# A change to a kernel

A Trainium2 kernel in Tile for eight cores. Each change is traced through the code before it is run; then its result is given, and at the end why.

## The inputs

From the reference program:

~~~python
D_MODEL = 2048
BATCH = 1
SEQ = 256
DEPTH = 1
N_MEM = 256
CONV_WIDTH = D_MODEL // 2
CONV_K = 3
HG_HEADS = 8
HG_KEY_DIM = 128
HG_VAL_DIM = D_MODEL // 2 // HG_HEADS
HG_FWIDTH = HG_HEADS * HG_KEY_DIM
HG_VWIDTH = HG_HEADS * HG_VAL_DIM
HG_CHUNK = 64
LOG_TINY = 1e-30
MEM_HEADS = 4
MEM_HEAD_DIM = D_MODEL // 2 // MEM_HEADS
MEM_WIDTH = MEM_HEADS * MEM_HEAD_DIM
BRANCH_WIDTH = D_MODEL // 2
N_BRANCH = 3
FFN_DIM = 256 * (-(-8 * D_MODEL // (3 * 256)))
RMS_EPS = 1e-6
IN_SPLITS = [CONV_WIDTH, CONV_WIDTH, CONV_WIDTH,
             HG_FWIDTH, HG_FWIDTH, HG_VWIDTH, HG_VWIDTH,
             MEM_WIDTH,
             D_MODEL, D_MODEL, D_MODEL]
N_IN = sum(IN_SPLITS)
kernel_name = 'hybrid_conv_hgrn2_memxattn_block'
_drawn_inputs = setup_float32
def setup_float32(seed: int = 0) -> dict:
    key = jax.random.key(0)
    ks = jax.random.split(key, 20)
    def nrm(k, shape, scale):
        return jax.random.normal(k, shape, jnp.float32) * scale
    def gain(k):
        return 1.0 + nrm(k, (DEPTH, D_MODEL), 0.02)
    return {
        'x': nrm(ks[0], (BATCH, SEQ, D_MODEL), 1.0),
        'mem': nrm(ks[1], (BATCH, N_MEM, D_MODEL), 1.0),
        'w_in': nrm(ks[2], (DEPTH, D_MODEL, N_IN), D_MODEL ** -0.5),
        'conv_mix_w': nrm(ks[3], (DEPTH, CONV_K, CONV_WIDTH), CONV_K ** -0.5),
        'hg_lower_bounds': nrm(ks[4], (DEPTH, HG_FWIDTH), 0.1),
        'hg_norm_w': 1.0 + nrm(ks[5], (DEPTH, HG_VWIDTH), 0.02),
        'w_mem_kv': nrm(ks[6], (DEPTH, D_MODEL, 2 * MEM_WIDTH), D_MODEL ** -0.5),
        'w_branch': nrm(ks[7], (DEPTH, N_BRANCH, BRANCH_WIDTH, D_MODEL), BRANCH_WIDTH ** -0.5),
        'w_out': nrm(ks[8], (DEPTH, D_MODEL, D_MODEL), D_MODEL ** -0.5),
        'norm_mix_pre': gain(ks[9]),
        'norm_mix_post': gain(ks[10]),
        'norm_mem': gain(ks[11]),
        'norm_ffn_pre': gain(ks[12]),
        'norm_ffn_post': gain(ks[13]),
        'w_ffn_up': nrm(ks[14], (DEPTH, D_MODEL, 2 * FFN_DIM), D_MODEL ** -0.5),
        'conv_ffn_w': nrm(ks[15], (DEPTH, CONV_K, FFN_DIM), CONV_K ** -0.5),
        'conv_ffn_b': nrm(ks[16], (DEPTH, FFN_DIM), 0.01),
        'w_ffn_down': nrm(ks[17], (DEPTH, FFN_DIM, D_MODEL), FFN_DIM ** -0.5),
    }
def setup_float32(seed=0):
    import zlib
    import numpy as np
    out = dict(_drawn_inputs(seed))
    spreads = {}
    factors = {'hg_norm_w': 27.154,
     'norm_mix_post': 3.478,
     'norm_mem': 8.0,
     'norm_ffn_pre': 3.504,
     'norm_ffn_post': 16.631,
     'conv_ffn_b': 24.296}
    for name, (base, spread) in spreads.items():
        noise = np.random.default_rng([zlib.crc32(name.encode()), seed]).standard_normal(out[name].shape)
        drawn = base * np.exp(spread * noise) if base else spread * noise
        out[name] = __import__('jax').numpy.asarray(drawn.astype(out[name].dtype))
    for name, factor in factors.items():
        out[name] = (out[name] * factor).astype(out[name].dtype)
    return out
def setup_inputs():
    return {k: jnp.asarray(v).astype(jnp.bfloat16) for k, v in setup_float32(0).items()}
~~~

## The kernel

This version passes the check below.

~~~python
import numpy as np
import concourse.bass as bass
from concourse import mybir
from concourse.libnrt import CoreAddress, get_dma_mask_from_physical
F32 = mybir.dt.float32
BF = mybir.dt.bfloat16
I8 = mybir.dt.int8
ACTF = mybir.ActivationFunctionType
ALU = mybir.AluOpType
AX = mybir.AxisListType
ALL = ("core_a", "core_b", "hbm")
GROUPS = [list(range(8))]
EPS = 1e-6
TINY = 1e-30
LN2 = 0.6931471805599453
def input_shard_spec():
    return {
        "mem": (None, ALL, None),
        "conv_mix_w": (None, None, ALL),
        "hg_lower_bounds": (None, ALL),
        "hg_norm_w": (None, ALL),
        "w_branch": (None, None, None, ALL),
        "w_out": (None, ALL, None),
        "conv_ffn_w": (None, None, ALL),
        "conv_ffn_b": (None, ALL),
        "w_ffn_down": (None, ALL, None),
    }
def kernel(tc, ins, outs):
    nc = tc.nc
    V, S, PE, GP, SP = nc.vector, nc.scalar, nc.tensor, nc.gpsimd, nc.sync
    out = outs[0]
    pid = SP.snap(SP.partition_id())
    hd = SP.snap(pid // 2)
    parity = SP.snap(pid % 2)
    w_in = ins["w_in"][0]
    w_mkv = ins["w_mem_kv"][0]
    w_up = ins["w_ffn_up"][0]
    w_br = ins["w_branch"][0]
    w_out = ins["w_out"][0]
    w_dn = ins["w_ffn_down"][0]
    import contextlib
    with contextlib.ExitStack() as st:
        cp = st.enter_context(tc.sbuf_pool(name="cp", bufs=1))
        wp = st.enter_context(tc.sbuf_pool(name="wp", bufs=9))
        xp = st.enter_context(tc.sbuf_pool(name="xp", bufs=2))
        tp = st.enter_context(tc.sbuf_pool(name="tp", bufs=1))
        t2 = st.enter_context(tc.sbuf_pool(name="t2", bufs=2))
        pp = st.enter_context(tc.psum_pool(name="pp", bufs=4))
        st.enter_context(tc.manual_schedule(engines={mybir.EngineType.PE, mybir.EngineType.Activation, mybir.EngineType.DVE}))
        ring = [0]
        def ps(shape, dt=F32):
            if ring[0] is not None:
                ring[0] = 1 - ring[0]
            return pp.tile(shape, dt, name="ps", tag="pd" if ring[0] else "ps")
        def big(shape, dt, nm):
            return tp.tile(shape, dt, name=nm, tag="rr", bufs=3)
        warm = cp.tile([128, 512], BF, name="warm")
        V.memset(warm[:], 0.0)
        def keep_warm(n, w=512):
            p = ps([128, 512])
            for _ in range(n):
                PE.matmul(p[:, 0:w], lhsT=warm[:, 0:128], rhs=warm[:, 0:w], start=True, stop=True)
        keep_warm(8)
        idones = cp.tile([128, 256], BF, name="idones")
        ident, ones = idones[:, 0:128], idones[:, 128:256]
        def select(ap, pattern, base, mult, op=ALU.is_ge):
            GP.affine_select(out=ap, in_=ap, pattern=pattern, compare_op=op, fill=0.0, base=base, channel_multiplier=mult)
        GP.memset(ident, 1.0)
        select(ident, [[-1, 128]], 0, 1, ALU.is_equal)
        GP.memset(ones, 1.0 / 128)
        stgA = cp.tile([16, 128], BF, name="stgA")
        S.dma_start(out=stgA[:], in_=ins["norm_mix_pre"][0].rearrange("(k p) -> k p", p=128))
        stf = cp.tile([64, 128], BF, name="stf")
        V.memset(stf[:], 0.0)
        cw, cbias = ins["conv_ffn_w"][0], ins["conv_ffn_b"]
        for i, c0 in enumerate((0, 128, 256, 448, 576)):
            S.dma_start(out=stf[3 * i:3 * i + 3, :], in_=cw[:, c0:c0 + 128])
        S.dma_start(out=stf[15:18, 0:64], in_=cw[:, 384:448])
        S.dma_start(out=stf[18:21, :], in_=cbias[0, 0:384].rearrange("(k p) -> k p", p=128))
        S.dma_start(out=stf[21:23, :], in_=cbias[0, 448:704].rearrange("(k p) -> k p", p=128))
        S.dma_start(out=stf[23:24, 0:64], in_=cbias[0:1, 384:448])
        S.preload_act_table_set("natural_log_exp_and_others")
        blk = cp.tile([128, 2, 128], F32, name="blk")
        masks = cp.tile([128, 7, 128], I8, name="masks")
        stg = cp.tile([64, 128], BF, name="stg")
        fo = tp.tile([128, 2, 256], F32, name="fo", tag="fo")
        sc = tp.tile([128, 2, 128], BF, name="sc")
        u = tp.tile([128, 258], F32, name="u")
        GP.memset(stg[:], 0.0)
        GP.dma_start(out=stg[16:32, :], in_=ins["norm_mem"][0].rearrange("(k p) -> k p", p=128))
        GP.dma_start(out=stg[35:36, :], in_=ins["hg_lower_bounds"][:, :])
        GP.dma_start(out=stg[32:35, :], in_=ins["conv_mix_w"][0])
        GP.dma_start(out=stg[36:37, :], in_=ins["hg_norm_w"][:, :])
        GP.memset(fo[:], 1.0)
        GP.memset(sc[:], 0.0)
        GP.memset(u[:, 0:2], 0.0)
        GP.memset(blk[:], 1.0 / 2048)
        for i, n in enumerate((4, 8)):
            v = blk[:, i, :].rearrange("p (n w) -> p n w", w=n)
            select(v, [[-n, 128 // n], [0, n]], 0, 1)
            select(v, [[n, 128 // n], [0, n]], n - 1, -1)
        GP.memset(masks[:], 0.0)
        for l, w in enumerate((64, 32, 16, 8, 4, 2)):
            v = masks[:, l, :].rearrange("p (n h w) -> p n h w", h=2, w=w)[:, :, 1, :]
            GP.memset(v, 1.0)
            select(v, [[-2 * w, 64 // w], [0, w]], 0, 1)
            select(v, [[2 * w, 64 // w], [0, w]], w - 1, -1)
        GP.memset(masks[:, 6, :], 1.0)
        v = masks[:, 6, :].rearrange("p (n w) -> p n w", w=2)
        select(v, [[-2, 64], [0, 2]], 0, 1)
        select(v, [[2, 64], [1, 2]], 0, -1)
        def cvec(val, nm):
            t = cp.tile([128, 1], F32, name=nm)
            V.memset(t[:], val)
            return t
        epst, two50, ln50, mhalf = cvec(EPS, "epst"), cvec(2.0 ** -50, "two50"), cvec(-50.0 * LN2, "ln50"), cvec(-0.5, "mhalf")
        zero = cvec(0.0, "zero")
        onesf = cp.tile([128, 128], F32, name="onesf")
        V.memset(onesf[:], 1.0)
        bulk = []
        ready = {}
        def load(dst, src, after=None, depth=2, last=True):
            i = SP.dma_start(out=dst, in_=src)
            if after is not None:
                tc.add_manual_dep(i.ins, after.ins.name,
                                  mybir.DependencyInfo(mybir.DependencyClass.Sync, mybir.DependencyReason.DATA),
                                  reason="behind an exchange")
            if len(bulk) >= 7:
                tc.add_manual_dep(i.ins, bulk[-depth].ins.name,
                                  mybir.DependencyInfo(mybir.DependencyClass.Sync, mybir.DependencyReason.DATA),
                                  reason="few bulk loads in flight")
            if last:
                bulk.append(i)
        def chunk(name):
            return wp.tile([128, 16, 256], BF, name=name, tag="w")
        def cols(name, src, off, after=(None, None)):
            t = chunk(name)
            r = src[:, bass.ds(off, 256)].rearrange("(k p) n -> p k n", p=128)
            for h in range(2):
                load(t[:, 8 * h:8 * h + 8, :], r[:, 8 * h:8 * h + 8, :], after[h])
            return t
        xin = xp.tile([128, 2, 2048], BF, name="xin", tag="x8")
        memo = tp.tile([128, 512], BF, name="memo", tag="m1")
        for t in range(2):
            for h in range(2):
                load(xin[:, t, 1024 * h:1024 * h + 1024], ins["x"][0, 128 * t:128 * t + 128, 1024 * h:1024 * h + 1024])
        wP1 = cols("wP1", w_in, hd * 256 + parity * 1024 + 4096)
        SP.dma_start(out=memo[:], in_=ins["mem"][0].rearrange("t (q c) -> (t q) c", q=4))
        wP2 = cols("wP2", w_in, hd * 256 + parity * 3072 + 3072)
        wP5 = cols("wP5", w_in, hd * 256 + parity * 1024 + 1024)
        wP4 = cols("wP4", w_in, (1 - parity) * 7168 + hd * 256)
        rF = cp.tile([128, 256], F32, name="rF")
        rI = cp.tile([128, 256], F32, name="rI")
        rQ, rG, rV, rCB, rCC, rCV = [cp.tile([128, 256], BF, name="r" + n) for n in ("Q", "G", "V", "CB", "CC", "CV")]
        kT = cp.tile([128, 2, 256], BF, name="kT")
        kR = tp.tile([128, 2, 256], BF, name="kR", tag="m3")
        vA, vB = [tp.tile([128, 256], BF, name=n, tag=g) for n, g in (("vA", "ym"), ("vB", "yb"))]
        qT = cp.tile([128, 2, 256], BF, name="qT")
        yr = [cp.tile([128, 8, 256], BF, name="yr%d" % b) for b in range(3)]
        mixr = [cp.tile([128, 8, 256], BF, name="mixr%d" % t) for t in range(2)]
        h2r = [cp.tile([128, 8, 16, 16], BF, name="h2r%d" % t) for t in range(2)]
        mT = xp.tile([128, 8, 8, 32], BF, name="mT", tag="x8")
        hold = tc.collective(replica_groups=GROUPS, sems=14, shared_outs=[
            t[:] for t in [mT, rF, rI, rQ, rG, vA, vB, rCB, rCC, rCV, kR, qT] + yr + mixr + h2r])
        cc = hold.__enter__()
        def pair_send(slot, sends, arrive, count=32):
            sem = cc.sems[slot]
            for arm in tc.SwitchCoreId([mybir.EngineType.Pool], n=128):
                phys = arm.pa.phys
                for dst, src, j in sends(phys % 2):
                    to = CoreAddress.from_physical(phys - phys % 2 + j)
                    cc.remote_dma(dst, src, remote_sem=sem, pid=to.pnc, routing_id=to.rid,
                                  dma_engine_mask=get_dma_mask_from_physical(phys, phys - phys % 2 + j))
            cc.wait_inc(sem, count, acquire=[t for t in arrive])
        def halves(e, even, odd):
            return lambda par: [((odd if par else even)[:], e[:, j, :], j) for j in range(2)]
        junk = big([128, 2048], BF, "junk")
        def trans(src, dst, gain, h, t, eng):
            pt = ps([128, 8, 128], BF)
            for k in range(8):
                kk = 8 * h + k
                PE.transpose(pt[:, k, :], src[:, t, 128 * kk:128 * (kk + 1)], ident)
            nv = {V: 8, S: 0, None: 4}[eng]
            if nv:
                V.tensor_tensor(dst[:, 8 * h:8 * h + nv, 128 * t:128 * (t + 1)], pt[:, 0:nv, :],
                                gain[:, 8 * h:8 * h + nv].unsqueeze(2).to_broadcast([128, nv, 128]), ALU.mult)
            for k in range(nv, 8):
                kk = 8 * h + k
                S.activation(dst[:, kk, 128 * t:128 * (t + 1)], pt[:, k, :], ACTF.Copy, scale=gain[:, kk:kk + 1])
        pstA = ps([128, 16], BF)
        PE.transpose(pstA[:], stgA[:], ident[0:16, 0:16])
        gx = cp.tile([128, 16], F32, name="gx")
        V.tensor_copy(gx[:], pstA[:])
        hT = tp.tile([128, 16, 256], BF, name="hT", tag="hT")
        ssx = cp.tile([128, 2], F32, name="ssx")
        ssm = cp.tile([128, 1], F32, name="ssm")
        rm = cp.tile([128, 1], F32, name="rm")
        trans(xin, hT, gx, 0, 0, V)
        trans(xin, hT, gx, 1, 0, S)
        trans(xin, hT, gx, 0, 1, V)
        trans(xin, hT, gx, 1, 1, None)
        keep_warm(4)
        S.activation(junk[:], xin[:, 0, :], ACTF.Square, accum_out=ssx[:, 0:1])
        junkv = big([128, 2048], BF, "junkv")
        V.scalar_tensor_tensor(junkv[:], xin[:, 1, :], 1.0, xin[:, 1, :], ALU.mult, ALU.mult, accum_out=ssx[:, 1:2])
        def proj2(w, rhs, between=None):
            p = ps([128, 2, 256])
            for c in range(2):
                for k in range(16):
                    PE.matmul(p[:, c, :], lhsT=w[:, k, 128 * c:128 * c + 128], rhs=rhs(k), start=(k == 0), stop=(k == 15))
                if between is not None and c == 0:
                    between()
            return p
        def xk(k):
            return hT[:, k, :]
        par = cp.tile([128, 64], F32, name="par")
        gm = par[:, 16:32]
        rt = cp.tile([128, 2], F32, name="rt")
        dg = tp.tile([128, 2, 128], F32, name="dg")
        mnb = tp.tile([128, 512], BF, name="mnb", tag="m2")
        def stats():
            pst = ps([128, 64], BF)
            PE.transpose(pst[:], stg[:], ident[0:64, 0:64])
            S.activation(rt[:], ssx[:], ACTF.Ln, bias=epst[:], scale=1.0 / 2048)
            S.activation(rt[:], rt[:], ACTF.Exp, scale=-0.5)
            for t in range(2):
                V.tensor_scalar(dg[:, t, :], ident, rt[:, t:t + 1], None, ALU.mult)
            V.tensor_copy(par[:], pst[:])
        def mem_stats():
            prm = ps([128, 1])
            PE.matmul(prm[:], lhsT=blk[:, 0, :], rhs=ssm[:], start=True, stop=True)
            S.activation(rm[:], prm[:], ACTF.Ln, bias=epst[:])
            S.activation(rm[:], rm[:], ACTF.Exp, scale=-0.5)
            V.tensor_scalar(mnb[:], memo[:], rm[:], None, ALU.mult)
        def mem_part():
            pmt = ps([128, 4, 128], BF)
            for k in range(4):
                PE.transpose(pmt[:, k, :], mnb[:, 128 * k:128 * k + 128], ident)
            ms8 = big([128, 8, 256], BF, "ms8")
            ms = ms8[:, 0:2, :].rearrange("p j (k t) -> p (j k) t", k=8)
            for k in range(4):
                V.tensor_tensor(ms.rearrange("p (q k) t -> p k t q", q=4)[:, k, :, :],
                                pmt[:].rearrange("p k (t q) -> p k t q", q=4)[:, k, :, :],
                                gm.rearrange("p (q k) -> p k q", q=4)[:, k, :].unsqueeze(1).to_broadcast([128, 32, 4]),
                                ALU.mult)
            ready["ms"] = V.tensor_copy(ms8[:, 2:8, :].rearrange("p (h j) f -> p h (j f)", j=2),
                                        ms8[:, 0:2, :].rearrange("p j f -> p (j f)").unsqueeze(1).to_broadcast([128, 3, 512]))
            n_ = cc.remote_dma_broadcast_einops(
                mT[:].rearrange("p r k t -> p r (k t)"), ms8[:].rearrange("p s f -> p (s f)"),
                remote_sem=cc.sems[12], rearrange="R p (S f) -> S p R f", sizes=dict(S=8, f=256))
            cc.wait_inc(cc.sems[12], n_, acquire=[mT[:]])
        p1 = proj2(wP1, xk, stats)
        def scaled(p, dt):
            e = big([128, 2, 256], dt, "e") if dt == F32 else t2.tile([128, 2, 256], dt, name="e")
            ready["e"] = V.tensor_tensor(e[:], p[:], Rx[:].unsqueeze(1).to_broadcast([128, 2, 256]), ALU.mult)
            return e
        pr = ps([128, 256])
        PE.matmul(pr[:], lhsT=onesf[:], rhs=dg[:].rearrange("p a b -> p (a b)"), start=True, stop=True)
        Rx = cp.tile([128, 256], F32, name="Rx")
        S.copy(Rx[:], pr[:])
        e1 = scaled(p1, F32)
        S.activation(junk[:, 0:512], memo[:], ACTF.Square, accum_out=ssm[:])
        pair_send(0, halves(e1, rF, rI), [rF[:], rI[:]])
        lb = cp.tile([128, 8], F32, name="lb")
        V.tensor_tensor(lb[:, 0:1], par[:, 35:36], par[:, 35:36], ALU.subtract)
        S.activation(lb[:, 1:2], lb[:, 0:1], ACTF.Exp)
        V.reciprocal(lb[:, 2:3], lb[:, 1:2])
        V.tensor_tensor(lb[:, 3:4], lb[:, 1:2], lb[:, 2:3], ALU.mult)
        V.tensor_tensor(lb[:, 4:5], lb[:, 3:4], lb[:, 3:4], ALU.subtract)
        V.tensor_scalar(lb[:, 4:5], lb[:, 4:5], 0.0, 1.0, ALU.max, ALU.min)
        V.tensor_scalar(lb[:, 5:6], lb[:, 4:5], TINY, None, ALU.add)
        V.tensor_scalar(lb[:, 6:7], lb[:, 4:5], -1.0, 1.0, ALU.mult, ALU.add)
        V.tensor_tensor(lb[:, 7:8], lb[:, 5:6], lb[:, 6:7], ALU.add)
        p2 = proj2(wP2, xk, mem_stats)
        e2 = scaled(p2, BF)
        pair_send(1, halves(e2, rQ, rG), [rQ[:], rG[:]])
        ready2 = ready["e"]
        def t1(nm, shape=(128, 256), dt=F32):
            return tp.tile(list(shape), dt, name=nm, tag=nm)
        def silu_a(z):
            zc = t2.tile([128, 256], F32, name="zc", tag="f1", bufs=4)
            V.tensor_scalar(zc[:], z, -40.0, None, ALU.max)
            S.activation(zc[:], zc[:], ACTF.Exp, scale=-1.0)
            S.activation(zc[:], zc[:], ACTF.Ln, bias=1.0)
            S.activation(zc[:], zc[:], ACTF.Exp, scale=-1.0)
            return zc
        ef, Lf, l2, sg, kt, lf, bt = [t1(n) for n in ("ef", "Lf", "l2", "sg", "kt", "lf", "bt")]
        V.tensor_scalar(ef[:], rF[:], -75.0, None, ALU.max)
        S.activation(ef[:], ef[:], ACTF.Exp, scale=-1.0)
        S.activation(Lf[:], ef[:], ACTF.Ln, bias=two50[:], scale=2.0 ** -50)
        S.activation(l2[:], ef[:], ACTF.Ln, bias=lb[:, 7:8], scale=lb[:, 5:6])
        mem_part()
        wP3 = chunk("wP3")
        for h, dep in enumerate((ready2, ready["ms"])):
            load(wP3[:, 8 * h:8 * h + 8, :],
                 w_mkv[bass.ds(parity * 1024, 1024), bass.ds(hd * 256 + 1024 * h, 256)].rearrange("(k p) n -> p k n", p=128), dep)
        wG = [cols("wG0", w_in, pid * 256 + 8192)]
        wG.append(cols("wG1", w_in, pid * 256 + 8192 + 2048))
        wG.append(cols("wG2", w_in, pid * 256 + 8192 + 4096))
        wBr = []
        for b in range(3):
            t = chunk("wBr%d" % b) if b != 1 else wBr[0]
            o = 8 if b == 1 else 0
            load(t[:, o:o + 8, :], w_br[b].rearrange("(k p) n -> p k n", p=128))
            wBr.append(t)
        wO = chunk("wO")
        wOv = wO[:].rearrange("p a b -> p (a b)").rearrange("p (k n) -> p k n", k=2)
        for h in range(2):
            c = slice(1024 * h, 1024 * h + 1024)
            load(wOv[:, :, c], w_out[:, c].rearrange("(k p) n -> p k n", p=128))
        p5 = proj2(wP5, xk)
        V.scalar_tensor_tensor(lf[:], l2[:], -50.0 * LN2, Lf[:], ALU.add, ALU.subtract)
        for c in range(2):
            s = slice(128 * c, 128 * c + 128)
            V.tensor_tensor_scan(bt[:, s], lf[:, s], zero[:].to_broadcast([128, 128]), 0.0, ALU.add, ALU.add)
        S.activation(sg[:], Lf[:], ACTF.Exp, bias=ln50[:], scale=-1.0)
        odd = lf[:].rearrange("p (n h) -> p n h", h=2)[:, :, 1]
        fov = fo[:].rearrange("p a (n h) -> p a n h", h=2)
        S.activation(fov[:, 0, :, 1], odd, ACTF.Exp)
        S.activation(fov[:, 1, :, 1], odd, ACTF.Exp, scale=-1.0)
        X = tp.tile([128, 7, 256], F32, name="X", tag="X")
        G = tp.tile([128, 7, 256], BF, name="G", tag="G")
        def decay(l, w):
            nb = 128 // w
            bv = bt[:].rearrange("p (n h w) -> p n h w", h=2, w=w)
            xv = X[:, l, :].rearrange("p (n h w) -> p n h w", h=2, w=w)
            ref = bv[:, :, 0, w - 1:w].to_broadcast([128, nb, w])
            V.tensor_tensor(xv[:, :, 0, :], ref, bv[:, :, 0, :], ALU.subtract)
            V.tensor_tensor(xv[:, :, 1, :], bv[:, :, 1, :], ref, ALU.subtract)
        def pair_gram(l, w):
            def vw(t):
                return t.rearrange("p (n h w) -> p n h w", h=2, w=w)
            xv, gv = vw(X[:, l, :]), vw(G[:, l, :])
            V.tensor_tensor(gv[:, :, 0, :], xv[:, :, 0, :], vw(kt[:])[:, :, 0, :], ALU.mult)
            V.tensor_tensor(gv[:, :, 1, :], xv[:, :, 1, :], vw(qt[:])[:, :, 1, :], ALU.mult)
        zq = silu_a(rQ[:])
        LW = (64, 32, 16, 8, 4, 2)
        nref = cp.tile([128, 2], F32, name="nref")
        bc = bt[:].rearrange("p (c n) -> p c n", c=2)
        V.tensor_scalar(nref[:], bc[:, :, 63], -1.0, None, ALU.mult)
        S.activation(X[:, 6, 0:128], bt[:, 0:128], ACTF.Exp, scale=-1.0, bias=bt[:, 127:128])
        S.activation(X[:, 6, 128:256], bt[:, 128:256], ACTF.Exp)
        for c in range(2):
            o = 128 * c
            S.activation(X[:, 0, o:o + 64], bt[:, o:o + 64], ACTF.Exp, scale=-1.0, bias=bt[:, o + 63:o + 64])
            S.activation(X[:, 0, o + 64:o + 128], bt[:, o + 64:o + 128], ACTF.Exp, bias=nref[:, c:c + 1])
        decay(1, 32)
        e5 = scaled(p5, BF)
        pair_send(4, halves(e5, rCC, rCV), [rCC[:], rCV[:]])
        p4 = proj2(wP4, xk)
        V.scalar_tensor_tensor(kt[:], ef[:], lb[:, 6:7], sg[:], ALU.mult, ALU.mult)
        qt = t1("qt")
        V.scalar_tensor_tensor(qt[:], rQ[:], 128.0 ** -0.5, zq[:], ALU.mult, ALU.mult)
        qb = t1("qb", (128, 2, 256), BF)
        GP.tensor_tensor(qb[:, 0, :], qt[:], fo[:, 0, :], ALU.mult)
        GP.tensor_tensor(qb[:, 1, :], kt[:], fo[:, 1, :], ALU.mult)
        for l in (2, 3):
            decay(l, LW[l])
        S.activation(X[:, 1:4, :], X[:, 1:4, :], ACTF.Exp)
        for l in range(4, 6):
            decay(l, LW[l])
        S.activation(X[:, 4:6, :], X[:, 4:6, :], ACTF.Exp)
        rIb = t1("rIb", dt=BF)
        S.copy(rIb[:], rI[:])
        for l in (0, 1):
            pair_gram(l, LW[l])
        e4 = scaled(p4, BF)
        pair_send(3, lambda p: [(rCB[:], e4[:, j, :], j) if p else
                                (qT[:].rearrange("p a b -> p (a b)"), e4[:].rearrange("p a b -> p (a b)"), j)
                                for j in range(2)], [qT[:], rCB[:]])
        GP.tensor_tensor(u[:, 2:258], rCV[:], rCC[:], ALU.mult)
        cv = t1("cv")
        cu = t1("cu")
        for i in range(3):
            GP.tensor_tensor((cu if i else cv)[:], u[:, i:i + 256], par[:, 32 + i:33 + i].to_broadcast([128, 256]), ALU.mult)
            if i:
                GP.tensor_tensor(cv[:], cv[:], cu[:], ALU.add)
        for l in (2, 3, 4, 5):
            pair_gram(l, LW[l])
        pair_gram(6, 128)
        zs = silu_a(rG[:])
        vt = t1("vt", (128, 2, 128), BF)
        mv = t1("mv", (128, 2, 128), BF)
        def tok_major(src, dst):
            p = ps([128, 2, 128], BF)
            for t in range(2):
                PE.transpose(p[:, t, :], src[:, 128 * t:128 * t + 128], ident)
            S.copy(dst[:], p[:])
        tok_major(rIb, vt)
        sct = t1("sct", (128, 128), BF)
        pgs = []
        def grams():
            for l0 in range(0, 8, 2):
                pg = ps([128, 2, 2, 128])
                pgs.append(pg)
                for l in (l0, l0 + 1):
                    if l == 7:
                        PE.matmul(pg[:, 1, 0, :], lhsT=G[:, 6, 0:128], rhs=G[:, 6, 128:256], start=True, stop=True)
                        continue
                    for c in range(2):
                        s = slice(128 * c, 128 * c + 128)
                        if l < 6:
                            PE.matmul(pg[:, l - l0, c, :], lhsT=G[:, l, s], rhs=G[:, l, s], start=True, stop=True)
                        else:
                            PE.matmul(pg[:, 0, c, :], lhsT=qb[:, 1, s], rhs=qb[:, 0, s], start=True, stop=True)
            S.copy(sct[:], pgs[3][:, 1, 0, :])
        def mem_proj(h):
            p = ps([128, 2, 256])
            for c in range(2):
                for k in range(8):
                    PE.matmul(p[:, c, :], lhsT=wP3[:, 8 * h + k, 128 * c:128 * c + 128], rhs=mT[:, :, k, :],
                              start=(k == 0), stop=(k == 7))
            e = t2.tile([128, 2, 256], BF, name="e")
            S.copy(e[:], p[:])
            return p, e
        pk, ek = mem_proj(0)
        pair_send(2, lambda p: [(kR[:].rearrange("p a b -> p (a b)"), ek[:].rearrange("p a b -> p (a b)"), 1 - p)], [kR[:]], 16)
        grams()
        pv, ev = mem_proj(1)
        pair_send(13, lambda p: [((vB if p else vA)[:], ev[:, j, :], j) for j in range(2)], [vA[:], vB[:]])
        def keep_scores(l):
            V.copy_predicated(sc[:], masks[:, l, :].unsqueeze(1).to_broadcast([128, 2, 128]), pgs[l // 2][:, l % 2, :, :])
        gt = [cp.tile([128, 3, 2, 128], BF, name="gt%d" % t) for t in range(2)]
        def gate(zg, b, c, tok):
            sl = slice(128 * tok, 128 * tok + 128)
            p = ps([128, 128])
            for k in range(16):
                PE.matmul(p[:], lhsT=wG[b][:, k, 128 * c:128 * c + 128], rhs=hT[:, k, sl], start=(k == 0), stop=(k == 15))
            V.tensor_tensor(zg[:, b, c, :], p[:], Rx[:, sl], ALU.mult)
        zg0 = tp.tile([128, 3, 2, 128], F32, name="zg", tag="zg")
        zg1 = tp.tile([128, 3, 2, 128], F32, name="zg1", tag="zg1")
        for l in range(7):
            keep_scores(l)
        sgg = tp.tile([128, 256], F32, name="sgg", tag="m2")
        V.scalar_tensor_tensor(sgg[:], rG[:], 1.0, zs[:], ALU.mult, ALU.mult)
        gate(zg0, 0, 0, 0)
        def gather_y(b, src):
            sem = cc.sems[5 + b]
            n = cc.remote_dma_broadcast_einops(yr[b][:], src[:], remote_sem=sem, repeat="R p f -> S p R f")
            cc.wait_inc(sem, n, acquire=[yr[b][:]])
        po = ps([128, 256])
        PE.matmul(po[:, 0:128], lhsT=vt[:, 0, :], rhs=sc[:, 0, :], start=True, stop=True)
        PE.matmul(po[:, 128:256], lhsT=vt[:, 0, :], rhs=sct[:], start=True, stop=False)
        PE.matmul(po[:, 128:256], lhsT=vt[:, 1, :], rhs=sc[:, 1, :], start=False, stop=True)
        osq = t1("osq", dt=BF)
        S.activation(osq[:], po[:], ACTF.Square)
        gate(zg0, 0, 1, 0)
        V.tensor_tensor(kT[:], pk[:], kR[:], ALU.add)
        pn = ps([128, 256])
        PE.matmul(pn[:], lhsT=ones, rhs=osq[:], start=True, stop=True)
        ro = tp.tile([128, 256], F32, name="ro", tag="m1")
        S.activation(ro[:], pn[:], ACTF.Ln, bias=epst[:])
        S.activation(ro[:], ro[:], ACTF.Exp, scale=-0.5)
        V.tensor_tensor(ro[:], ro[:], sgg[:], ALU.mult)
        yb = t1("yb", dt=BF)
        V.scalar_tensor_tensor(yb[:], po[:], par[:, 36:37], ro[:], ALU.mult, ALU.mult)
        gate(zg0, 1, 0, 0)
        ya = t1("ya", dt=BF)
        GP.tensor_tensor(ya[:], rCB[:], cv[:], ALU.mult)
        gather_y(0, ya)
        gather_y(1, yb)
        GP.tensor_tensor(rV[:], vA[:], vB[:], ALU.add)
        pscs, pes = [], []
        for t in range(2):
            psc = ps([128, 256])
            for c in range(2):
                PE.matmul(psc[:], lhsT=qT[:, c, 128 * t:128 * t + 128], rhs=kT[:, c, :], start=(c == 0), stop=(c == 1))
            pscs.append(psc)
        for t in range(2):
            mx = t2.tile([128, 1], F32, name="mx")
            V.reduce_max(mx[:], pscs[t][:], axis=AX.X)
            V.tensor_scalar(mx[:], mx[:], -1.0 / 16, None, ALU.mult)
            pe_ = t2.tile([128, 256], F32, name="pe_", tag="f1", bufs=4)
            sm = t2.tile([128, 1], F32, name="sm")
            S.activation(pe_[:], pscs[t][:], ACTF.Exp, bias=mx[:], scale=1.0 / 16, accum_out=sm[:])
            pes.append((pe_, sm))
        pbs = []
        for pe_, sm in pes:
            V.reciprocal(sm[:], sm[:])
            pb = t2.tile([128, 256], BF, name="pb", tag="hb", bufs=3)
            V.tensor_scalar(pb[:], pe_[:], sm[:], None, ALU.mult)
            pbs.append(pb)
        gate(zg0, 1, 1, 0)
        tok_major(rV, mv)
        gate(zg1, 0, 0, 1)
        pT = tp.tile([128, 2, 256], BF, name="pT", tag="m3")
        ptp = ps([128, 2, 256], BF)
        for t in range(2):
            for m in range(2):
                PE.transpose(ptp[:, m, 128 * t:128 * t + 128], pbs[t][:, 128 * m:128 * m + 128], ident)
        S.copy(pT[:], ptp[:])
        gate(zg0, 2, 0, 0)
        pym = ps([128, 256])
        for m in range(2):
            PE.matmul(pym[:], lhsT=mv[:, m, :], rhs=pT[:, m, :], start=(m == 0), stop=(m == 1))
        ym = t1("ym", dt=BF)
        V.tensor_copy(ym[:], pym[:])
        gather_y(2, ym)
        gate(zg0, 2, 1, 0)
        gate(zg1, 0, 1, 1)
        gate(zg1, 1, 0, 1)
        S.preload_act_table_set("gelu_apprx_tanh_and_others")
        S.activation(gt[0][:], zg0[:], ACTF.Tanh, scale=0.5)
        gb = tp.tile([128, 6, 258], F32, name="gb", tag="X")
        V.memset(gb[:, :, 0:2], 0.0)
        upr = w_up.rearrange("(k p) n -> p k n", p=128)
        wUx = [wp.tile([128, 8, 384], BF, name="wUx%d" % q, tag="w") for q in range(2)]
        wUh = [wp.tile([128, 6, 640], BF, name="wUh%d" % q, tag="w") for q in range(3)]
        wUv = [wp.tile([128, 8, 384], BF, name="wUv%d" % q, tag="w") for q in range(2)]
        def up_load(dst, k0, nk, c0, n, after=None):
            load(dst, upr[:, k0:k0 + nk, bass.ds(pid * 704 + c0, n)], after, 3)
        def up_x(q, after=None):
            for h in (0, 4):
                up_load(wUx[q][:, h:h + 4, :], 8 * q + h, 4, 0, 384, after)
        def up_h(q, h, after=None):
            nk = 4 if q == 2 else 6
            up_load(wUh[q][:, 0:nk, 320 * h:320 * h + 320], 6 * q, nk, 5632 * h + 384, 320, after)
        def up_v():
            for h in range(2):
                up_load(wUv[h][:], 8 * h, 8, 5632, 384)
        wX = big([128, 16, 128], BF, "wX")
        def adjoin(q, copy):
            nk = 4 if q == 2 else 6
            copy(wX[:, 6 * q:6 * q + nk, :].rearrange("p k (s c) -> p k s c", s=2),
                 wUh[q][:, 0:nk, :].rearrange("p k (s c) -> p k s c", s=2)[:, :, :, 0:64])
        FT = [(384, 64, 15, 23), (448, 128, 9, 21), (576, 128, 12, 22), (0, 128, 0, 18), (128, 128, 3, 19), (256, 128, 6, 20)]
        def up_w(c0, value, k):
            if c0 < 384:
                return (wUv if value else wUx)[k // 8][:, k % 8, c0:c0 + 128]
            if c0 == 384:
                return wX[:, k, :]
            w = wUh[min(k // 6, 2)][:, k - 6 * min(k // 6, 2), :]
            return w[:, c0 - 384 + 320 * value:c0 - 256 + 320 * value]
        wD = []
        def down_load(c, after=None):
            t = chunk("wD%d" % c) if c < 2 else tp.tile([128, 16, 256], BF, name="wD2", tag="hT")
            tv = t[:].rearrange("p a b -> p (a b)").rearrange("p (k n) -> p k n", k=2)
            for k in range(2):
                r0, n = FT[2 * c + k][:2]
                load(tv[0:n, k, :], w_dn[r0:r0 + n, :], after)
                wD.append(tv[:, k, :])
        up_x(0)
        gains = {}
        xres = cp.tile([128, 2, 256], BF, name="xres")
        def gain(name):
            gains[name] = cp.tile([128, 256], BF, name="r_" + name)
            src = ins[name][0:1, :].rearrange("o (g c) -> o g c", g=8).to_broadcast([16, 8, 256])
            load(gains[name][:], src, None, 4, False)
        def residual(t):
            load(xres[:, t, :], ins["x"][0, bass.ds(pid * 16 + 128 * t, 16), :].rearrange("t (g c) -> (t g) c", g=8),
                 None, 4, False)
        gain("norm_mix_post")
        gain("norm_ffn_pre")
        residual(0)
        residual(1)
        def send_parts(part, rr, slot):
            n = cc.remote_dma_broadcast_einops(
                rr, part[:], remote_sem=cc.sems[slot], rearrange="R (S t) (g c) -> S (t g) R c",
                sizes=dict(S=8, t=16, g=8, c=256))
            cc.wait_inc(cc.sems[slot], n, acquire=[rr])
        def sum_parts(rr):
            pm = ps([128, 256])
            for r in range(8):
                PE.matmul(pm[:], lhsT=ident, rhs=rr[:, r, :], start=(r == 0), stop=(r == 7))
            return pm
        def rstd_a(v):
            sq = t2.tile([128, 256], BF, name="sqj", tag="hb", bufs=3)
            ss = t2.tile([128, 1], F32, name="ssq")
            S.activation(sq[:], v, ACTF.Square, accum_out=ss[:])
            return ss
        def rstd_b(ss):
            pr = ps([128, 1])
            PE.matmul(pr[:], lhsT=blk[:, 1, :], rhs=ss[:], start=True, stop=True)
            return pr
        def rstd_c(pr, on_act):
            r = t2.tile([128, 1], F32, name="rsd")
            if on_act:
                S.activation(r[:], pr[:], ACTF.Ln, bias=epst[:])
                S.activation(r[:], r[:], ACTF.Exp, scale=-0.5)
            else:
                V.tensor_scalar(r[:], pr[:], EPS, None, ALU.add)
                GP.tensor_tensor(r[:], r[:], mhalf[:], ALU.pow)
            return r
        x1 = tp.tile([128, 2, 256], F32, name="x1", tag="fo")
        def merge_start():
            return ps([128, 2, 2, 128]), ps([128, 2, 128])
        def merge_b(t, c, b, pm):
            ts = slice(128 * t, 128 * t + 128)
            dst = pm[1][:, c, :] if b == 2 else pm[0][:, b, c, :]
            for k in range(8):
                w = wBr[b][:, (8 if b == 1 else 0) + k, 128 * c:128 * c + 128]
                PE.matmul(dst, lhsT=w, rhs=yr[b][:, k, ts], start=(k == 0), stop=(k == 7))
        def weigh_a(t, pm):
            pr = t2.tile([128, 3, 2, 128], F32, name="mpr", bufs=1)
            V.scalar_tensor_tensor(pr[:, 0:2, :, :], gt[t][:, 0:2, :, :], 1.0, pm[0][:], ALU.add, ALU.mult)
            return pr
        def weigh_s(pr):
            V.tensor_tensor(pr[:, 0, :, :], pr[:, 0, :, :], pr[:, 1, :, :], ALU.add)
        def weigh_b(t, pm, pr):
            V.scalar_tensor_tensor(pr[:, 2, :, :], gt[t][:, 2, :, :], 1.0, pm[1][:], ALU.add, ALU.mult)
        def weigh_c(pr, mg):
            V.tensor_tensor(mg[:], pr[:, 0, :, :], pr[:, 2, :, :], ALU.add)
        def mix_out(mg):
            part = big([128, 2048], BF, "part")
            for n in range(4):
                o = slice(512 * n, 512 * n + 512)
                po_ = ps([128, 512])
                for k in range(2):
                    PE.matmul(po_[:], lhsT=mg[:, k, :], rhs=wOv[:, k, o], start=(k == 0), stop=(k == 1))
                if n == 3:
                    S.mul(part[:, 1792:2048], po_[:, 256:512], 0.5)
                    ready["part"] = V.tensor_scalar(part[:, 1536:1792], po_[:, 0:256], 0.5, None, ALU.mult)
                elif n % 2 == 0:
                    S.mul(part[:, o], po_[:], 0.5)
                else:
                    ready["part"] = V.tensor_scalar(part[:, o], po_[:], 0.5, None, ALU.mult)
            return part
        def chain1(t, part, fill=(None, None)):
            send_parts(part, mixr[t][:], 8 + t)
            yield
            pm = sum_parts(mixr[t][:])
            ss = rstd_a(pm[:])
            pg = t2.tile([128, 256], F32, name="pg", tag="f1", bufs=4)
            yield
            pr = rstd_b(ss)
            V.tensor_tensor(pg[:], pm[:], gains["norm_mix_post"][:], ALU.mult)
            r = rstd_c(pr, t == 0)
            if fill[0]:
                fill[0]()
            yield
            V.scalar_tensor_tensor(x1[:, t, :], pg[:], r[:], xres[:, t, :], ALU.mult, ALU.add)
            yield
            ss2 = rstd_a(x1[:, t, :])
            yield
            pr = rstd_b(ss2)
            V.tensor_tensor(pg[:], x1[:, t, :], gains["norm_ffn_pre"][:], ALU.mult)
            r2 = rstd_c(pr, t == 0)
            if fill[1]:
                fill[1]()
            yield
            h2 = t2.tile([128, 256], BF, name="h2", tag="hb", bufs=3)
            V.tensor_scalar(h2[:], pg[:], r2[:], None, ALU.mult)
            yield
            pt = ps([128, 2, 128], BF)
            for c in range(2):
                PE.transpose(pt[:, c, :], h2[:, 128 * c:128 * c + 128], ident)
            hs = t2.tile([128, 8, 2, 16], BF, name="hs")
            ready["hs"] = V.tensor_copy(hs[:].rearrange("p g c t -> p c t g"), pt[:].rearrange("p c (t g) -> p c t g", g=8))
            n = cc.remote_dma_broadcast_einops(
                h2r[t][:].rearrange("p r k t -> p r (k t)"), hs[:].rearrange("p g c t -> p (g c t)"),
                remote_sem=cc.sems[10 + t], repeat="R p f -> S p R f")
            cc.wait_inc(cc.sems[10 + t], n, acquire=[h2r[t][:]])
            yield
        mg0 = t2.tile([128, 2, 128], BF, name="mg")
        pm0 = merge_start()
        for b in (0, 1):
            for c in range(2):
                merge_b(0, c, b, pm0)
        wa0 = weigh_a(0, pm0)
        weigh_s(wa0)
        for c in range(2):
            merge_b(0, c, 2, pm0)
        weigh_b(0, pm0, wa0)
        weigh_c(wa0, mg0)
        gate(zg1, 1, 1, 1)
        pm1 = merge_start()
        wa1 = []
        def fill0():
            merge_b(1, 1, 1, pm1)
        def fill1():
            wa1.append(weigh_a(1, pm1))
            weigh_s(wa1[0])
        ch = chain1(0, mix_out(mg0), (fill0, fill1))
        next(ch)
        up_x(1, ready["part"])
        for q, h in ((0, 0), (0, 1), (1, 0)):
            up_h(q, h, ready["part"])
        gate(zg1, 2, 0, 1)
        gate(zg1, 2, 1, 1)
        psf = ps([128, 64], BF)
        PE.transpose(psf[:], stf[:], ident[0:64, 0:64])
        fpar = cp.tile([128, 64], F32, name="fpar")
        V.tensor_copy(fpar[:], psf[:])
        S.activation(gt[1][:], zg1[:], ACTF.Tanh, scale=0.5)
        S.preload_act_table_set("natural_log_exp_and_others")
        for c in range(2):
            merge_b(1, c, 0, pm1)
        next(ch)
        merge_b(1, 0, 1, pm1)
        for _ in range(3):
            next(ch)
        for c in range(2):
            merge_b(1, c, 2, pm1)
        keep_warm(2)
        for _ in range(2):
            next(ch)
        weigh_b(1, pm1, wa1[0])
        keep_warm(4)
        mg1 = t2.tile([128, 2, 128], BF, name="mg")
        next(ch)
        weigh_c(wa1[0], mg1)
        S.preload_act_table_set("gelu_apprx_tanh_and_others")
        up_h(1, 1, ready["hs"])
        ch1 = chain1(1, mix_out(mg1))
        for h in range(2):
            up_h(2, h, ready["part"])
        up_v()
        gain("norm_ffn_post")
        next(ch1)
        for c in range(3):
            down_load(c)
        ffnr = xp.tile([128, 2, 8, 256], BF, name="ffnr", tag="x8")
        fr = xp.tile([128, 2, 8, 256], BF, name="fr", tag="x8")
        act = tp.tile([128, 2, 6, 128], BF, name="act", tag="G")
        def up_tile(t, c0, value, p=None, ks=range(16)):
            p = ps([128, 128]) if p is None else p
            for k in ks:
                PE.matmul(p[:].rearrange("p (r t) -> p r t", r=8), lhsT=up_w(c0, value, k),
                          rhs=h2r[t][:, :, k, :], start=(k == 0), stop=(k == 15))
            return p
        def up_half(t, between):
            b0 = 128 * t
            ge = tp.tile([128, 6, 128], F32, name="ge", tag="zg1" if t else "zg")
            pv = {}
            late = []
            def flush():
                while late:
                    late.pop()()
            def gate_tile(c, i):
                c0, n, tap0, bias = FT[c]
                p = up_tile(t, c0, False)
                between(i + 0.5)
                if n == 64:
                    pv[c] = p
                S.copy(gb[0:n, c, 2 + b0:130 + b0], p[0:n, :])
                cv_ = t2.tile([128, 128], F32, name="cvf", tag="f1", bufs=4)
                def tap(i):
                    return fpar[0:n, tap0 + i:tap0 + i + 1]
                S.activation(cv_[0:n, :], p[0:n, :], ACTF.Identity, bias=fpar[0:n, bias:bias + 1], scale=tap(2))
                flush()
                between(i + 0.75)
                for j in (1, 0):
                    V.scalar_tensor_tensor(cv_[0:n, :], gb[0:n, c, b0 + j:b0 + j + 128], tap(j), cv_[0:n, :],
                                           ALU.mult, ALU.add)
                late.append(lambda: S.activation(ge[0:n, c, :], cv_[0:n, :], ACTF.Gelu_apprx_tanh))
            def value_tile(c, i):
                if c == 1:
                    flush()
                if FT[c][1] == 64:
                    V.tensor_tensor(act[0:64, t, c, :], pv[c][64:128, :], ge[0:64, c, :], ALU.mult)
                    return
                p = up_tile(t, FT[c][0], True)
                between(i + 0.5)
                V.tensor_tensor(act[:, t, c, :], p[:], ge[:, c, :], ALU.mult)
            def value_tiles(cs, i):
                ptiles = [ps([128, 128]) for _ in cs]
                for h in range(2):
                    for c, p in zip(cs, ptiles):
                        up_tile(t, FT[c][0], True, p, range(8 * h, 8 * h + 8))
                        if h:
                            V.tensor_tensor(act[:, t, c, :], p[:], ge[:, c, :], ALU.mult)
            order = [(gate_tile, 3), (gate_tile, 4), (gate_tile, 5), (gate_tile, 1), (gate_tile, 2), (gate_tile, 0), (value_tile, 1),
                     (value_tile, 0), (value_tile, 2), (value_tiles, (3, 4, 5))]
            for i, (f, c) in enumerate(order):
                f(c, i)
                between(i + 1)
        def down_start():
            return [pp.tile([128, 512], F32, name="pd", tag="pd") for _ in range(4)]
        def down_mm(t, pds, c, n):
            q = FT[c][1]
            PE.matmul(pds[n][:], lhsT=act[0:q, t, c, :], rhs=wD[c][0:q, 512 * n:512 * n + 512], start=(c == 0), stop=(c == 5))
        def down_part(t, pds, cs, between=None):
            for c in cs:
                for n in range(4):
                    down_mm(t, pds, c, n)
                if between is not None:
                    between(c)
        def down_end(t, pds):
            part = big([128, 2048], BF, "part")
            for n in range(4):
                o = 512 * n
                for c in (4, 5):
                    down_mm(t, pds, c, n)
                if n == 3:
                    V.tensor_copy(part[:, o:o + 256], pds[n][:, 0:256])
                    S.copy(part[:, o + 256:o + 512], pds[n][:, 256:512])
                elif n % 2 == 0:
                    S.copy(part[:, o:o + 512], pds[n][:])
                else:
                    V.tensor_copy(part[:, o:o + 512], pds[n][:])
            return part
        def finish(t, pm, ss):
            pr = rstd_b(ss)
            pg = t2.tile([128, 256], F32, name="pg", tag="f1", bufs=4)
            V.tensor_tensor(pg[:], pm[:], gains["norm_ffn_post"][:], ALU.mult)
            r = rstd_c(pr, True)
            fin = t2.tile([128, 256], BF, name="fin", tag="hb", bufs=3)
            ready["fin%d" % t] = V.scalar_tensor_tensor(fin[:], pg[:], r[:], x1[:, t, :], ALU.mult, ALU.add)
            cuts = ((0, 128),) if t == 0 else ((0, 64), (64, 128))
            for i, (a, b) in enumerate(cuts):
                sem = cc.sems[2 + t + i]
                n = cc.remote_dma_broadcast_einops(fr[a:b, t, :, :], fin[a:b, :], remote_sem=sem, repeat="R p f -> S p R f")
                cc.wait_inc(sem, n, acquire=[fr[a:b, t, :, :]])
        def store(t, a, b, eng, after=None):
            dst = out[0, 128 * t:128 * t + 128, :].rearrange("(R t) (g c) -> t g R c", R=8, g=8)[a // 8:b // 8]
            i = eng.dma_start(out=dst.rearrange("t g R c -> (t g) R c"), in_=fr[a:b, t, :, :])
            if after is not None:
                tc.add_manual_dep(i.ins, after.ins.name,
                                  mybir.DependencyInfo(mybir.DependencyClass.Sync, mybir.DependencyReason.DATA),
                                  reason="behind an exchange")
        steps = {3: 1, 3.5: 1, 4: 1, 4.5: 1, 5.5: 1, 5.75: 1, 8.5: 1}
        def during_up(i):
            if i in (1, 2, 4):
                adjoin(i // 2 if i > 2 else i - 1, GP.tensor_copy)
            for _ in range(steps.get(i, 0)):
                next(ch1)
        ring[0] = None
        up_half(0, during_up)
        hold.__exit__(None, None, None)
        hold = tc.collective(replica_groups=GROUPS, sems=5, shared_outs=[ffnr[:], fr[:]])
        cc = hold.__enter__()
        pd0 = down_start()
        down_part(0, pd0, (0, 1))
        def down_0(i):
            if i == 7:
                down_part(0, pd0, (2, 3))
                send_parts(down_end(0, pd0), ffnr[:, 0, :, :], 0)
        up_half(1, down_0)
        S.preload_act_table_set("natural_log_exp_and_others")
        pd1 = down_start()
        rr = ffnr[:, 0, :, :]
        a = big([128, 4, 256], F32, "rsa")
        V.tensor_tensor(a[:], rr[:, 0:4, :], rr[:, 4:8, :], ALU.add)
        V.tensor_tensor(a[:, 0:2, :], a[:, 0:2, :], a[:, 2:4, :], ALU.add)
        m = t2.tile([128, 256], F32, name="rsum", tag="f1", bufs=4)
        V.tensor_tensor(m[:], a[:, 0, :], a[:, 1, :], ALU.add)
        ss = rstd_a(m[:])
        down_part(1, pd1, range(4), lambda c: finish(0, m, ss) if c == 3 else None)
        send_parts(down_end(1, pd1), ffnr[:, 1, :, :], 1)
        keep_warm(4)
        keep_warm(4)
        store(0, 0, 128, SP)
        keep_warm(4)
        pm = sum_parts(ffnr[:, 1, :, :])
        finish(1, pm, rstd_a(pm[:]))
        store(1, 0, 64, SP)
        store(1, 64, 128, S)
        hold.__exit__(None, None, None)
~~~

## The check

Each version is built for the chip and then run in the instruction-level simulator with its race detector on. The run must end, and the outputs must be finite and agree with the reference within bounds. A version can fail by a data race, a semaphore race, a deadlock, NaN or inf, wrong values, a read of memory that it has not written, or a refusal by the build. The simulator fills memory that was never written with NaN and refuses most reads of bytes that still belong to an earlier tile. Tile gives a tile its slot at its first write; tiles of one tag take their slots in the order in which the code first writes them, while other ready work may be reordered; a deadlock over slots is found when the kernel is built.

## Change 1, to the kernel above

~~~diff
--- before.py
+++ after.py
@@ -70,15 +70,9 @@
         GP.memset(ones, 1.0 / 128)
         stgA = cp.tile([16, 128], BF, name="stgA")
         S.dma_start(out=stgA[:], in_=ins["norm_mix_pre"][0].rearrange("(k p) -> k p", p=128))
-        stf = cp.tile([64, 128], BF, name="stf")
-        V.memset(stf[:], 0.0)
-        cw, cbias = ins["conv_ffn_w"][0], ins["conv_ffn_b"]
-        for i, c0 in enumerate((0, 128, 256, 448, 576)):
-            S.dma_start(out=stf[3 * i:3 * i + 3, :], in_=cw[:, c0:c0 + 128])
-        S.dma_start(out=stf[15:18, 0:64], in_=cw[:, 384:448])
-        S.dma_start(out=stf[18:21, :], in_=cbias[0, 0:384].rearrange("(k p) -> k p", p=128))
-        S.dma_start(out=stf[21:23, :], in_=cbias[0, 448:704].rearrange("(k p) -> k p", p=128))
-        S.dma_start(out=stf[23:24, 0:64], in_=cbias[0:1, 384:448])
+        stf = cp.tile([4, 704], BF, name="stf")
+        S.dma_start(out=stf[0:3, :], in_=ins["conv_ffn_w"][0])
+        S.dma_start(out=stf[3:4, :], in_=ins["conv_ffn_b"][:, :])
         S.preload_act_table_set("natural_log_exp_and_others")
         blk = cp.tile([128, 2, 128], F32, name="blk")
         masks = cp.tile([128, 7, 128], I8, name="masks")
@@ -523,7 +517,7 @@
             nk = 4 if q == 2 else 6
             copy(wX[:, 6 * q:6 * q + nk, :].rearrange("p k (s c) -> p k s c", s=2),
                  wUh[q][:, 0:nk, :].rearrange("p k (s c) -> p k s c", s=2)[:, :, :, 0:64])
-        FT = [(384, 64, 15, 23), (448, 128, 9, 21), (576, 128, 12, 22), (0, 128, 0, 18), (128, 128, 3, 19), (256, 128, 6, 20)]
+        FT = [(384, 64), (448, 128), (576, 128), (0, 128), (128, 128), (256, 128)]
         def up_w(c0, value, k):
             if c0 < 384:
                 return (wUv if value else wUx)[k // 8][:, k % 8, c0:c0 + 128]
@@ -678,7 +672,8 @@
         gate(zg1, 2, 0, 1)
         gate(zg1, 2, 1, 1)
         psf = ps([128, 64], BF)
-        PE.transpose(psf[:], stf[:], ident[0:64, 0:64])
+        for i, (c0, n) in enumerate(FT):
+            PE.transpose(psf[0:n, 4 * i:4 * i + 4], stf[:, c0:c0 + n], ident[0:4, 0:4])
         fpar = cp.tile([128, 64], F32, name="fpar")
         V.tensor_copy(fpar[:], psf[:])
         S.activation(gt[1][:], zg1[:], ACTF.Tanh, scale=0.5)
@@ -727,7 +722,7 @@
                 while late:
                     late.pop()()
             def gate_tile(c, i):
-                c0, n, tap0, bias = FT[c]
+                c0, n = FT[c]
                 p = up_tile(t, c0, False)
                 between(i + 0.5)
                 if n == 64:
@@ -735,8 +730,8 @@
                 S.copy(gb[0:n, c, 2 + b0:130 + b0], p[0:n, :])
                 cv_ = t2.tile([128, 128], F32, name="cvf", tag="f1", bufs=4)
                 def tap(i):
-                    return fpar[0:n, tap0 + i:tap0 + i + 1]
-                S.activation(cv_[0:n, :], p[0:n, :], ACTF.Identity, bias=fpar[0:n, bias:bias + 1], scale=tap(2))
+                    return fpar[0:n, 4 * c + i:4 * c + i + 1]
+                S.activation(cv_[0:n, :], p[0:n, :], ACTF.Identity, bias=fpar[0:n, 4 * c + 3:4 * c + 4], scale=tap(2))
                 flush()
                 between(i + 0.75)
                 for j in (1, 0):
@@ -810,10 +805,14 @@
                                   reason="behind an exchange")
         steps = {3: 1, 3.5: 1, 4: 1, 4.5: 1, 5.5: 1, 5.75: 1, 8.5: 1}
         def during_up(i):
-            if i in (1, 2, 4):
-                adjoin(i // 2 if i > 2 else i - 1, GP.tensor_copy)
+            if i == 0.5:
+                adjoin(0, GP.tensor_copy)
+            if i == 2:
+                adjoin(1, S.copy)
             for _ in range(steps.get(i, 0)):
                 next(ch1)
+            if i == 4:
+                adjoin(2, V.tensor_copy)
         ring[0] = None
         up_half(0, during_up)
         hold.__exit__(None, None, None)
~~~

### Trace

1. The diff, hunk by hunk.
 - Hunk 1: `stf` goes from [64, 128] (with a V memset and nine row loads) to [4, 704], filled by two S-queue DMAs.
 - Hunk 2: `FT` entries shrink to (c0, n). The tap and bias columns are dropped.
 - Hunk 3: one transpose into all of `psf` becomes six transposes into `psf[0:n, 4*i:4*i+4]`. The copy `V.tensor_copy(fpar[:], psf[:])` is kept as it was.
 - Hunks 4 and 5: `gate_tile` reads `fpar` columns 4c to 4c+3.
 - Hunk 6: `during_up` moves the three `adjoin` copies to other moments or engines: GP at 0.5, S at 2, and V at 4 after the chain step.

2. Loads of `stf`. FFN_DIM = 256·ceil(16384/768) = 256·22 = 5632, and the shard is 5632/8 = 704 columns. `ins["conv_ffn_w"][0]` is therefore [3, 704] into `stf[0:3, :]`, and `ins["conv_ffn_b"][:, :]` is [1, 704] into `stf[3:4, :]`. Together they fill all 4×704 elements, so the removed memset leaves no hole in `stf`. Space per partition grows from 256 to 1408 bytes, a little over 1 KiB.

3. Index agreement. The transpose loop numbers `FT` by i, and `gate_tile` uses `4 * c + i` with c an index into the same `FT`. For c = 0: c0 = 384, n = 64, columns 0..3. For c = 3: c0 = 0, n = 128, columns 12..15. For c = 5: c0 = 256, columns 20..23. Row 3 of `stf` is the bias, so column 4c+3 is the bias, as `fpar[0:n, 4 * c + 3:4 * c + 4]` asks. Inside `tap(i)`, the parameter hides the outer i and c is the tile index. `down_load` takes `FT[...][:2]`, which still gives two values. No index is wrong here.

4. Are the six transposes legal? For i = 0 the output is `psf[0:64, 0:4]`, the input `stf[:, 384:448]` is [4, 64], and the identity is 4×4. For i = 5 the output is `psf[0:128, 20:24]` and the input is `stf[:, 256:384]`, [4, 128]. Output and input are both bf16. Each output starts at byte 8i, a multiple of 4, and has four elements. The Trainium skill's PSUM page says a 2-byte transpose writes two slots at a time as one 4-byte word, and that each element lands at its own address where runs are even and word-aligned. These are. The same page says such a transpose clears the bank's bits and overwrites without accumulating. Cleared bits do not remove data, so transpose 5 leaves the values of transposes 0 to 4 in place.

5. What do the six transposes cover of `psf`, which is [128, 64]?
 - i = 0: partitions 0..63, columns 0..3.
 - i = 1: partitions 0..127, columns 4..7.
 - i = 3: partitions 0..127, columns 12..15.
 - i = 5: partitions 0..127, columns 20..23.

 The union ends at column 23. Columns 24..63, which is 40 columns or 80 bytes on each of 128 partitions, get no write. Partitions 64..127 of columns 0..3 get none either, because `FT[0]` has n = 64.

6. Who reads those places? `V.tensor_copy(fpar[:], psf[:])` reads all 128 partitions and all 64 columns. Before the change, `PE.transpose(psf[:], stf[:], ident[0:64, 0:64])` wrote the whole 128×64, and the zeroed `stf` gave the unused rows defined values. Is there another writer of `psf` between its `ps([128, 64], BF)` and the copy? The lines between are only the loop of six transposes. Nothing writes columns 24..63.

7. What lies in those bytes? `ps` rotates the tags "ps" and "pd", four banks each. By `psf` every bank has held earlier tiles: the projections, gates, merges and `mix_out` make many calls. `psf` therefore takes a slot whose bytes 48..127 of each partition were last written for an earlier tile, for example a [128, 512] fp32 tile that fills the bank. The copy reads bytes that still hold another tile's data, and the simulator refuses such a read. Where they had never been written they would be NaN, which would also be a read of unwritten memory. Neither outcome depends on timing, since the access pattern is fixed.

8. Would the values matter? `gate_tile` reads `fpar[0:n, ...]` only within columns 0..23, and for c = 0 only partitions 0..63. Every consumed value is correct, so wrong values would not follow. The stray data would stay unused in `fpar`. The read itself is what the check rejects.

9. The `adjoin` moves. Order by index: gate c = 3, 4, 5, 1, 2, 0. `wX` is read only at c0 = 384, index 5. The calls come at 0.5 (q = 0), 2 (q = 1) and 4 (q = 2), all before it in code. `4 * 0.5` style keys do not clash: `i == 0.5` is produced by `between(i + 0.5)` at index 0. The copy has three free dimensions, one form for all three engines, SBUF to SBUF and bf16.

10. Could the S or V copy stall its in-order queue for ever? `adjoin(1)` on S waits for `up_h(1, 0, ready["part"])` and `up_h(1, 1, ready["hs"])`. That `hs` is from chain 0, whose instructions are issued before `up_half(0, ...)`. `adjoin(2)` on V waits for `up_h(2, h, ready["part"])`, with `part` from `mix_out(mg1)`, also earlier. Slots of tag "w" are nine: `wUh1` (15th) takes the slot of `wG0` (6th), and `wUh2` (16th) takes that of `wG1` (7th). Their last gates are issued before `up_half`. No wait leads back to the copies.

11. `wX` in tag "rr" with three slots: the order is junk, junkv, e1, ms8, part, part, wX. The seventh reuses the slot of `ms8`, whose broadcast finished long before. This is unchanged by the move from 1 to 0.5.

12. Weighing. The loads, indices, transposes and `adjoin` moves all hold. One fault remains: the full-tile copy of `psf` reads 40 columns, plus half of four more, that the new transposes never write. It occurs on every schedule and comes before `up_half`. The forecast is that the run will be refused at `V.tensor_copy(fpar[:], psf[:])`, as a read of bytes not written for this tile.

Verdict before the run: it reads memory that it has not written, or goes out of bounds (chance of passing: 4 in 100).

### Result

The version read memory that it had not written, or went out of bounds.

~~~text
concourse.bass_interp.WorkerFailure: Worker process crashed during simulation: 1 (exit code 1), 2 (exit code 1), 3 (exit code 1), 4 (exit code 1), 5 (exit code 1), 6 (exit code 1), 7 (exit code 1), 8 (exit code 1)
Worker 1 raised RuntimeError: Attempt to read data for psum tensor ps_2467 (id: 50) accessed memory that's potentially conflicting with
- ps_2332 (line 54, id: 40)
(The other workers' errors are in this exception's `raised`, and on stderr.)
~~~

## Trying a fix

Steps 5 to 7 found this: the refused psum tensor ps_2467 is `psf`, and ps_2332 is the earlier tile whose bytes remain there. The repair can restrict the copy to partitions 0..63 of columns 0..3 and all partitions of columns 4..23.

~~~diff
--- before.py
+++ after.py
@@ -676,5 +676,6 @@
             PE.transpose(psf[0:n, 4 * i:4 * i + 4], stf[:, c0:c0 + n], ident[0:4, 0:4])
         fpar = cp.tile([128, 64], F32, name="fpar")
-        V.tensor_copy(fpar[:], psf[:])
+        V.tensor_copy(fpar[0:64, 0:4], psf[0:64, 0:4])
+        V.tensor_copy(fpar[:, 4:24], psf[:, 4:24])
         S.activation(gt[1][:], zg1[:], ACTF.Tanh, scale=0.5)
         S.preload_act_table_set("natural_log_exp_and_others")
~~~

The two copies read exactly the rectangles the six transposes write, and they fill every element of `fpar` that `gate_tile` reads, including only 64 rows for c = 0. No tile or space is added, and the build already accepted the slots. What remains is a fault hidden behind the first, most likely in the moved `adjoin` copies, whose waits lead only to earlier work. A pass is expected. Chance of passing: 90 in 100.

The patched version passed the check.

The run confirms that the two narrower copies remove the refused read, and that the rest of the change passes beside them; the patched version was not run on a chip. The patch cures the fault. It adds no order and gives up no part of the change, only one extra VectorE instruction. By the code the first transpose could be mended instead: with `stf[:, 384:512]` as its input it would write all 128 partitions of columns 0..3, and one copy of columns 0..23 would then be enough. That version was not run. The `adjoin` moves passed together and were not tested one by one.

## Why change 1 failed

The rule comes from the check: most reads may touch only bytes written for the tile they name, and such a read of bytes that still belong to an earlier tile is refused. Before the change `PE.transpose(psf[:], stf[:], ident[0:64, 0:64])` protected the full copy.

On a chip the stale values would only fill `fpar` entries that `gate_tile` never uses, so by the code only the checker objects.

The trace in hindsight. The forecast was right, and by the right cause. Steps 5 to 7 decided it, and the message bears out step 7's earlier-tile branch, not its NaN branch.

Step 11 holds: with three slots over junk, junkv, e1, ms8, part, part, wX, the seventh shares the slot of the fourth, which is `ms8`, and no other tile of tag "rr" is first written before `wX`.

The patched version keeps the six transposes and the `adjoin` moves and passes, so steps 4, 9 and 10, which found them sound, are borne out together in the simulator.

To carry over. When one full-tile PSUM write is replaced by several partial ones, compare the union of the written partitions and columns with every later read of that tile, including a whole-tile copy the diff leaves untouched.
